# A change to a kernel

A Trainium2 kernel in Tile. Each change is traced through the code before it is run; then its result is given, and at the end why.

## The inputs

From the reference program:

~~~python
D_MODEL = 1024
BATCH = 1
SEQ = 512
DEPTH = 1
HG_HEADS = 4
HG_DK = 128
HG_DV = 128
HG_WIDTH = HG_HEADS * HG_DK
HG_CHUNK = 64
DA_HEADS = 4
DA_HEAD = 64
DA_VDIM = 2 * DA_HEAD
DA_QK_WIDTH = DA_HEADS * 2 * DA_HEAD
DA_WIDTH = DA_HEADS * DA_VDIM
Q_BLOCK = 128
ROPE_THETA = 10000.0
N_GROUPS = 4
EXPERTS_PER_GROUP = 8
N_EXPERTS = N_GROUPS * EXPERTS_PER_GROUP
TOP_K = 2
D_FF_EXPERT = 512
MOE_BLOCK = 128
EPS = 1e-6
IN_COLS = 4 * HG_WIDTH + 2 * DA_QK_WIDTH + DA_WIDTH + 2 * D_MODEL
N_MEM = 256
RMS_EPS = 1e-6
RW_HEADS = 8
RW_HEAD_DIM = 64
RW_WIDTH = RW_HEADS * RW_HEAD_DIM
RW_DECAY_LORA = 64
RW_AAA_LORA = 64
RW_GATE_LORA = 128
RW_GN_EPS = 64e-5
DSA_HEADS = 8
DSA_HEAD_DIM = 64
DSA_WIDTH = DSA_HEADS * DSA_HEAD_DIM
DSA_KV_RANK = 128
IDX_HEADS = 4
IDX_DIM = 64
IDX_TOPK_MAX = 256
X_HEADS = 4
X_HEAD_DIM = 256
X_WIDTH = X_HEADS * X_HEAD_DIM
N_EXPERTS_2 = N_GROUPS * EXPERTS_PER_GROUP
TOP_K_INNER = 2
D_EXPERT = 512
MOE_BLOCK_2 = 256
RW_COLS = sum(RW_SIZES)
def setup_inputs(seed=0):
    out = dict(first_inputs(seed))
    for name, value in second_inputs(seed + 1).items():
        if name != "x":
            out[name + "_2"] = value
    return out
def setup_inputs(seed=0):
    import zlib
    import numpy as np
    out = dict(_drawn_inputs(seed))
    spreads = {}
    factors = {'rw_w2_2': 5.525,
     'rw_a0_2': 3.102,
     'rw_k_k_2': 4.039,
     'rw_k_a_2': 3.235,
     'rw_ln_w_2': 3.67,
     'rw_ln_b_2': 5.35,
     'kv_norm_2': 5.374,
     'b_gate_2': 8.0,
     'norm_cross_2': 6.153,
     'norm_mem_2': 7.185,
     'b_router_g_2': 50.6,
     'b_router_e_2': 31.152,
     'norm_final_2': 7.755,
     'norm_ffn_2': 8.0}
    for name, (base, spread) in spreads.items():
        noise = np.random.default_rng([zlib.crc32(name.encode()), seed]).standard_normal(out[name].shape)
        drawn = base * np.exp(spread * noise) if base else spread * noise
        out[name] = jnp.asarray(drawn.astype(out[name].dtype))
    for name, factor in factors.items():
        out[name] = (out[name] * factor).astype(out[name].dtype)
    return out
~~~

## The kernel

This version passes the check below. Parts that the changes do not touch are left out, as marked.

~~~python
from contextlib import ExitStack
import math
import numpy as np
import concourse.bass as bass
import concourse.tile as tile
from concourse import mybir
import concourse._compat as _compat
def _quiet(msg, *args, **kwargs):
    pass
_compat.warn_once_per_call_stack = _quiet
_compat.log.warn_once_per_call_stack = _quiet
try:
    bass.log.warn_once_per_call_stack = _quiet
except Exception:
    pass
F32 = mybir.dt.float32
F32R = mybir.dt.float32r
BF = mybir.dt.bfloat16
I32 = mybir.dt.int32
U32 = mybir.dt.uint32
AF = mybir.ActivationFunctionType
ALU = mybir.AluOpType
AX = mybir.AxisListType
PSUM = bass.MemoryType.PSUM
T = 512
D = 1024
NEG = -1.0e30
def _slots(w, k0, n0):
    return w[k0 * 128:(k0 + 4) * 128, n0:n0 + 512].reshape(4, 128, 512).transpose(1, 0, 2).reshape(128, 2048)
def _blocks(w, n_list):
    return [_slots(w, k, n) for n in n_list for k in range(0, w.shape[0] // 128, 4)]
def _cols(v):
    return v.reshape(-1, 128).T
def _router(g, wg, we, bg, be):
    w = np.concatenate([g[wg][0], g[we][0]], axis=1)
    w = np.ascontiguousarray(w.reshape(8, 128, 36).transpose(1, 0, 2).reshape(128, 288))
    return w, np.concatenate([g[bg][0], g[be][0]]).reshape(1, 36)
def _experts(w1, w3, w2):
    out = np.empty((32, 6, 128, 4, 512), np.float32)
    for j, w in enumerate((w1, w3)):
        out[:, 2 * j:2 * j + 2] = w.reshape(32, 2, 4, 128, 512).transpose(0, 1, 3, 2, 4)
    out[:, 4:6] = w2.reshape(32, 4, 128, 2, 512).transpose(0, 3, 2, 1, 4)
    return out.reshape(32, 6, 128, 2048)
class Pack:
    def __init__(self):
        self.parts, self.at, self.n = [], {}, 0
    def add(self, name, a):
        self.at[name] = (self.n, a.shape[1])
        self.n += a.shape[1]
        self.parts.append(a)
    def array(self):
        return np.ascontiguousarray(np.concatenate(self.parts, axis=1), dtype=np.float32)
def prep(inp):
    g = {k: np.asarray(v) for k, v in inp.items()}
    A = {}
    A["x"] = np.ascontiguousarray(g["x"].reshape(4, 128, D))
    w = g["w_in"][0]
    order = [2048, 2560, 3072, 512, 0, 1024, 3584, 4096, 1536, 4608, 5120]
    s = _blocks(w, order)
    s += _blocks(g["w_branch_hg"][0], [0, 512])
    s += _blocks(g["w_branch_da"][0], [0, 512])
    s += _blocks(g["w_out"][0], [0, 512])
    A["wd1"] = np.stack(s)
    A["wr1"], A["br1"] = _router(g, "w_router_group", "w_router_expert", "b_router_group", "b_router_expert")
    A["wm1"] = _experts(g["w1"][0], g["w3"][0], g["w2"][0])
    p = Pack()
    p.add("norm_mix", _cols(g["norm_mix"][0]))
    p.add("hg_lb0", _cols(g["hg_lb"][0]))
    p.add("hg_lb1", _cols(g["hg_lb"][1]))
    p.add("hg_out_norm", _cols(g["hg_out_norm"][0]))
    p.add("da_out_norm", _cols(g["da_out_norm"][0]))
    p.add("norm_moe", _cols(g["norm_moe"][0]))
    A["cols1"] = p.array()
    qn, kn = g["da_q_norm"][0], g["da_k_norm"][0]
    sw = lambda v: np.concatenate([v[32:], v[:32]])
    A["rows1"] = np.concatenate([qn, kn, sw(qn), sw(kn), g["da_lambda"][0].reshape(-1)]).reshape(1, -1)
    w = g["w_in_2"][0]
    misc = np.concatenate([w[:, 1536:1792], w[:, 2432:2688]], axis=1)
    s = _blocks(misc, [0])
    ck = np.concatenate([w[:, 2688:2752], w[:, 2688:2752], w[:, 2304:2432], w[:, 2752:2756]], axis=1)
    ck = np.concatenate([ck, np.zeros((D, 252), np.float32)], axis=1)
    s += _blocks(ck, [0])
    s += _blocks(w, [1792, 0, 512, 1024])
    wpb = _blocks(g["w_proj_b_2"][0], [0, 512])
    s += _blocks(w, [2756, 3268, 3780, 4292])
    s += wpb
    s += _blocks(g["w_proj_a_2"][0], [0, 512])
    s += _blocks(g["w_out_2"][0], [0, 512])
    s += _blocks(g["w_ckv_2"][0], [0, 512, 1024, 1536])
    s += _blocks(g["w_cq_2"][0], [0, 512])
    s += _blocks(g["w_co_2"][0], [0, 512])
    A["wd2"] = np.stack(s)
    A["wr2"], A["br2"] = _router(g, "w_router_g_2", "w_router_e_2", "b_router_g_2", "b_router_e_2")
    if "w_e_gate_2" in g:
        A["wm2"] = _experts(g["w_e_gate_2"][0], g["w_e_up_2"][0], g["w_e_down_2"][0])
    p2 = Pack()
    for nm in ("norm_mix_2", "shift_mu_2", "rw_w0_2", "rw_a0_2", "rw_k_k_2", "rw_k_a_2", "rw_ln_w_2", "rw_ln_b_2",
               "b_gate_2", "norm_cross_2", "norm_mem_2", "norm_ffn_2"):
        p2.add(nm, _cols(g[nm][0]))
    p2.add("rw_r_k_2", _cols(g["rw_r_k_2"][0].reshape(-1)))
    A["cols2"] = p2.array()
    A["rows2"] = np.concatenate([g["kv_norm_2"][0], g["norm_final_2"]]).reshape(1, -1)
    A["mem"] = np.ascontiguousarray(g["mem_2"].reshape(2, 128, D))
    A["lora"] = np.concatenate([g["rw_w2_2"][0], g["rw_a2_2"][0]], axis=0)
    A["g2"] = np.ascontiguousarray(g["rw_g2_2"][0])
    wuk = g["w_uk_2"][0].transpose(1, 2, 0).reshape(4, 128, 128).transpose(1, 0, 2).reshape(128, 512)
    A["wukv"] = np.ascontiguousarray(np.concatenate([wuk, g["w_uv_2"][0].reshape(128, 512)], axis=1))
    pos = np.arange(T, dtype=np.float32)
    inv = (10000.0 ** (-np.arange(32, dtype=np.float32) / 32)).astype(np.float32)
    ang = pos[:, None] * inv[None, :]
    cs = np.cos(ang).astype(np.float32)
    sn = np.sin(ang).astype(np.float32)
    rope = np.concatenate([cs, cs, -sn, sn], axis=1)
    A["rope"] = np.ascontiguousarray(rope.reshape(4, 128, 128).transpose(1, 0, 2).reshape(128, 512))
    c = Pack()
    c.add("ident", np.eye(128, dtype=np.float32))
    i64 = np.arange(64)
    c.add("inc64", np.tile((i64[None, :] >= i64[:, None]).astype(np.float32), (2, 1)))
    c.add("reset", np.tile((np.arange(512) % 64 != 0).astype(np.float32)[None], (128, 1)))
    i = np.arange(128)
    c.add("negdiag", np.where(i[None, :] <= i[:, None], 0.0, NEG).astype(np.float32))
    cm = Pack()
    cm.add("iota", np.tile(np.arange(512, dtype=np.float32)[None], (128, 1)))
    cm.add("tri", (i[:, None] < i[None, :]).astype(np.float32))
    cm.add("pidx", i[:, None].astype(np.float32))
    cm.add("m64", np.tile(64.0 * np.arange(1, 8, dtype=np.float32)[None], (128, 1)))
    A["consts"] = c.array()
    A["constsm"] = cm.array()
    c2 = Pack()
    c2.add("bd64", np.kron(np.eye(2, dtype=np.float32), np.ones((64, 64), np.float32)))
    m = np.concatenate([i64[None, :] > i64[:, None], i64[None, :] >= i64[:, None]], axis=1).astype(np.float32)
    c2.add("mgram", np.tile(m, (2, 1)))
    A["consts2"] = c2.array()
    A["_at"] = {"cols1": p.at, "cols2": p2.at, "consts": c.at, "consts2": c2.at, "constsm": cm.at}
    return A
class Net:
    def __init__(self, tc, ins, out, at, dump=None):
        self.tc, self.nc, self.I, self.out, self.at = tc, tc.nc, ins, out, at
        self.dump = dump or {}
        self.es = ExitStack()
    def d(self, name, ap):
        if name in self.dump:
            self.nc.gpsimd.dma_start(self.dump[name], ap)
    def split(self, hi, lo, src, scale=None, lo_eng=None):
        self.nc.scalar.activation(hi, src, AF.Copy)
        (lo_eng or self.nc.vector).tensor_sub(lo, src, hi.bitcast(F32))
    def mm3(self, out, l, r, start, stop):
        nc = self.nc
        nc.tensor.matmul(out, l[0], r[0], start=start, stop=False)
        nc.tensor.matmul(out, l[0], r[1], start=False, stop=False)
        nc.tensor.matmul(out, l[1], r[0], start=False, stop=stop)
    def persistent(self, ring=2):
        tc, nc, es = self.tc, self.nc, self.es
        self.P = es.enter_context(tc.tile_pool(name="persist", bufs=1))
        self.ring = es.enter_context(tc.tile_pool(name="ring", bufs=ring))
        self.ps = es.enter_context(tc.tile_pool(name="ps", bufs=1, space=PSUM))
        P = self.P
        self.acc = P.tile([128, 4, D], F32, name="acc")
        n = sum(v[1] for v in self.at["consts"].values())
        self.cst = P.tile([128, n], F32, name="cst")
        self.dram = es.enter_context(tc.tile_pool(name="dram", bufs=1, space=bass.MemoryType.DRAM))
        self.eps = P.tile([128, 1], F32, name="eps")
        nc.vector.memset(self.eps, 1e-6)
    def c(self, name):
        o, n = self.at["consts"][name]
        return self.cst[:, o:o + n]
    def col(self, t, table, name):
        o, n = self.at[table][name]
        return t[:, o:o + n]
    def bank(self, tag, shape=(128, 512), bufs=1, dt=F32):
        return self.ps.tile(list(shape), dt, name="ps_" + tag, tag=tag, bufs=bufs)
    def _norm_tile(self, x, out, wk, junk=None):
        nc = self.nc
        ss = wk.tile([128, 2], F32, name="nrm_s", bufs=4)
        nc.scalar.activation(out if junk is None else junk, x, AF.Square, accum_out=ss[:, 0:1])
        nc.scalar.activation(ss[:, 1:2], ss[:, 0:1], AF.Sqrt, scale=1.0 / D, bias=self.eps)
        nc.vector.reciprocal(ss[:, 0:1], ss[:, 1:2])
        nc.vector.tensor_scalar(out, x, ss[:, 0:1], None, op0=ALU.mult)
    def _norm_tp(self, xs, gain, hi, lo):
        nc = self.nc
        banks = {}
        w = len(xs) * 128
        for t, x in enumerate(xs):
            for k in range(8):
                if t == 0:
                    banks[k] = self.bank("a", bufs=4) if k < 4 else self.bank("d%d" % (k - 4))
                nc.tensor.transpose(banks[k][:, t * 128:(t + 1) * 128], x[:, k * 128:(k + 1) * 128], self.c("ident"))
        for k in range(8):
            b = banks[k]
            nc.scalar.activation(hi[:, k, :w], b[:, :w], AF.Copy, scale=gain[:, k:k + 1])
            nc.vector.scalar_tensor_tensor(lo[:, k, :w], b[:, :w], gain[:, k:k + 1], hi[:, k, :w].bitcast(F32),
                                           op0=ALU.mult, op1=ALU.subtract)
    def wslot(self, src, pool=None):
        t = (pool or self.ring).tile([128, 4, 512], F32, name="wslot")
        self.nc.sync.dma_start(t, src.rearrange("p (k n) -> p k n", k=4))
        return t
    def plan(self, items, rings):
        assert not getattr(self, "todo", None) and not getattr(self, "ready", None)
        self.todo, self.ready, self.rings, self.turn = list(items), [], rings, 0
    def ahead(self, n, pool=None):
        while self.todo and len(self.ready) < n:
            p = pool or self.rings[self.turn % len(self.rings)]
            self.turn += 1
            self.ready.append(self.wslot(self.todo.pop(0), p))
    def next(self):
        self.ahead(1)
        return self.ready.pop(0)
    def dense(self, nk, act, mode, evac, wk, split_bufs=4, nt=4):
        nc = self.nc
        banks = [self.bank("d%d" % j) for j in range(4 if mode == "T" else nt)]
        for k in range(nk):
            if k % 4 == 0:
                raw = self.next()
            wh = wk.tile([128, 512], F32R, name="wh", bufs=split_bufs)
            wl = wk.tile([128, 512], F32R, name="wl", bufs=split_bufs)
            self.split(wh, wl, raw[:, k % 4, :])
            st, sp = k == 0, k == nk - 1
            ah, al = act[0][:, k, :], act[1][:, k, :]
            for j, b in enumerate(banks):
                c = slice(j * 128, (j + 1) * 128)
                if mode == "T":
                    self.mm3(b[:, :ah.shape[1]], (wh[:, c], wl[:, c]), (ah, al), st, sp)
                else:
                    self.mm3(b, (ah[:, c], al[:, c]), (wh, wl), st, sp)
        for j, b in enumerate(banks):
            evac(j, b)
    def dense1(self, before_out=None):
        tc, nc, I = self.tc, self.nc, self.I
        es = ExitStack()
        A = es.enter_context(tc.tile_pool(name="d1a", bufs=1))
        ex = ExitStack()
        B = ex.enter_context(tc.tile_pool(name="d1b", bufs=1, side="right"))
        wk = es.enter_context(tc.tile_pool(name="d1w", bufs=1))
        k4 = lambda shape: wk.tile(shape, F32, name="k4", bufs=3)
        k2 = lambda shape: wk.tile(shape, F32, name="k2", bufs=8)
        big = lambda tag, shape=(128, 4, 512), dt=F32: B.tile(list(shape), dt, name=tag, tag=tag)
        xin = big("C", (128, 4, D))
        for t in range(4):
            nc.sync.dma_start(xin[:, t, :], I["x"][t])
        nc.scalar.dma_start(self.cst, I["consts"])
        n = sum(v[1] for v in self.at["cols1"].values())
        cols = A.tile([128, n], F32, name="cols1")
        nc.scalar.dma_start(cols, I["cols1"])
        tmp = B.tile([128, 2048], F32, name="I", tag="I")
        rows = tmp[:, 0:512]
        r1 = I["rows1"]
        nc.gpsimd.dma_start(rows, bass.AP(tensor=r1.tensor, offset=r1.offset, ap=[[0, 128], [1, 512]]))
        rope = tmp[:, 512:1024].rearrange("p (t n) -> p t n", t=4)
        nc.gpsimd.dma_start(rope, I["rope"].rearrange("p (t n) -> p t n", t=4))
        col = lambda nm: self.col(cols, "cols1", nm)
        ident = self.c("ident")
        hT = [A.tile([128, 8, 512], F32R, name="hT%d" % i) for i in range(2)]
        for t in range(4):
            self._norm_tile(xin[:, t, :], xin[:, t, :], wk, junk=self.acc[:, t, :])
        self._norm_tp([xin[:, t, :] for t in range(4)], col("norm_mix"), hT[0], hT[1])
        raw = self.acc
        for i in range(2):
            self.dense(8, hT, "N",
                       lambda j, b, i=i: nc.scalar.activation(raw[:, j, i * 512:(i + 1) * 512], b, AF.Copy), wk)
        dv = big("B")
        self.dense(8, hT, "N", lambda j, b: nc.scalar.activation(dv[:, j, :], b, AF.Copy), wk)
        cc = tmp[:, 1024:1536].rearrange("p (t i d) -> p t i d", t=4, i=2)
        sx = tmp[:, 1536:2048].rearrange("p (t i d) -> p t i d", t=4, i=2)
        g4 = rows[:, 0:256].rearrange("p (s i d) -> p s i d", s=2, i=2)
        for i in range(2):
            nc.gpsimd.tensor_mul(cc[:, :, i, :], rope[:, :, 0:64], g4[:, 0, i][:, None, :].broadcast_to([128, 4, 64]))
            nc.gpsimd.tensor_mul(sx[:, :, i, :], rope[:, :, 64:128], g4[:, 1, i][:, None, :].broadcast_to([128, 4, 64]))
        lm = A.tile([128, 8], F32, name="lm")
        lt = k2([128, 2, 64])
        l4 = rows[:, 256:512].rearrange("p (a b d) -> p a b d", a=2, b=2)
        nc.vector.tensor_mul(lt, l4[:, :, 0, :], l4[:, :, 1, :])
        nc.vector.reduce_sum(lm[:, 0:2], lt, axis=AX.X)
        nc.scalar.activation(lm[:, 2:4], lm[:, 0:2], AF.Exp)
        nc.vector.tensor_sub(lm[:, 4:5], lm[:, 3:4], lm[:, 2:3])
        nc.vector.tensor_scalar(lm[:, 5:6], lm[:, 4:5], -(0.8 - 0.6 * math.exp(0.0)), None, op0=ALU.add)
        nlam = lm[:, 5:6]
        lb = A.tile([128, 4, 4], F32, name="lb")
        nc.vector.tensor_max(lb[:, 0, :], col("hg_lb0"), col("hg_lb1"))
        nc.vector.tensor_sub(lb[:, 1, :], col("hg_lb0"), lb[:, 0, :])
        nc.vector.tensor_sub(lb[:, 2, :], col("hg_lb1"), lb[:, 0, :])
        nc.scalar.activation(lb[:, 1:3, :], lb[:, 1:3, :], AF.Exp)
        nc.vector.tensor_add(lb[:, 0, :], lb[:, 1, :], lb[:, 2, :])
        nc.vector.reciprocal(lb[:, 3, :], lb[:, 0, :])
        nc.vector.tensor_mul(lb[:, 0, :], lb[:, 1, :], lb[:, 3, :])
        nc.vector.tensor_scalar(lb[:, 1, :], lb[:, 0, :], -0.5, 0.5, op0=ALU.mult, op1=ALU.add)
        nc.vector.tensor_add(lb[:, 2, :], lb[:, 0, :], lb[:, 1, :])
        gh = A.tile([128, 2], F32, name="gh")
        nc.vector.tensor_scalar(gh[:, 0:1], col("hg_out_norm"), 0.5, None, op0=ALU.mult)
        nc.vector.tensor_scalar(gh[:, 1:2], col("da_out_norm"), 1.0 - (0.8 - 0.6 * math.exp(0.0)), None, op0=ALU.mult)
        ones = A.tile([128, 128], F32, name="ones")
        nc.vector.memset(ones, 1.0)
        dgn = A.tile([128, 128], BF, name="dgn")
        nc.vector.tensor_copy(dgn, self.c("negdiag"))
        idb = A.tile([128, 128], BF, name="idb")
        nc.vector.tensor_copy(idb, ident)
        qkT = big("C", (128, 2, 4, 512))
        ss = A.tile([128, 4, 2, 8], F32, name="da_ss")
# ... lines 298 to 302 left out
        rr = A.tile([128, 4, 2, 8], F32, name="da_rr")
# ... lines 304 to 323 left out
        def out_norm(o, gcol):
            sq = k2([128, 512])
            nc.scalar.activation(sq, o, AF.Square)
            b = self.bank("a", bufs=4)
            nc.tensor.matmul(b, ones, sq, start=True, stop=True)
            r = k2([128, 512])
            nc.scalar.activation(sq, b, AF.Sqrt, scale=1.0 / 128, bias=self.eps)
            nc.vector.reciprocal(r, sq)
            nc.vector.scalar_tensor_tensor(sq, o, gcol, r, op0=ALU.mult, op1=ALU.mult)
            return sq
        yd = big("H", (128, 2, 4, 512), F32R)
        for h in range(4):
            aT = big("I")
            for i in range(4):
                n = (i + 1) * 128
                qs = slice(i * 128, n)
                st = wk.tile([128, 8], F32, name="da_st", bufs=4)
# ... lines 341 to 366 left out
            self.d("o_daT_%d" % h, od)
            self.split(yd[:, 0, h, :], yd[:, 1, h, :], out_norm(od, gh[:, 1:2]))
        th = big("D")
        self.dense(8, hT, "T", lambda j, b: nc.scalar.activation(th[:, j, :], b, AF.Tanh, scale=0.5), wk)
# ... lines 371 to 387 left out
        eend = A.tile([128, 4, 8], F32, name="eend")
# ... lines 389 to 408 left out
        S = wk.tile([128, 4, 128], F32, name="hgS", bufs=3)
        nc.vector.memset(S, 0.0)
        for m in range(4):
# ... lines 412 to 424 left out
            for p in range(2):
# ... lines 426 to 433 left out
                if 2 * m + p < 7:
# ... lines 435 to 437 left out
                    Sn = wk.tile([128, 4, 128], F32, name="hgS", bufs=3)
# ... lines 439 to 441 left out
                    S = Sn
        self.d("o_hgT", oT)
        gt = {}
        def gate(i, tag):
            gt[i] = av[:, (i - 2) * 2048:(i - 1) * 2048].rearrange("p (h t) -> p h t", h=4) if tag is None else big(tag)
            self.dense(8, hT, "T",
                       lambda j, b: nc.scalar.activation(gt[i][:, j, :], b, AF.Tanh, scale=0.5), wk)
# ... lines 449 to 451 left out
        on = {}
        def ev_og(j, b):
            s = k2([128, 512])
            nc.scalar.activation(s, b, AF.Tanh, scale=0.5)
            nc.vector.scalar_tensor_tensor(s, s, 1.0, b, op0=ALU.add, op1=ALU.mult)
            o = out_norm(oT[:, j, :], gh[:, 0:1])
            nc.gpsimd.tensor_mul(s, s, o)
            self.split(yh[:, 0, j, :], yh[:, 1, j, :], s)
        self.dense(8, hT, "T", ev_og, wk)
        gate(2, None)
        gate(3, None)
        mx = [A.tile([128, 8, 512], F32R, name="hT%d" % i, tag="hT%d" % i) for i in range(2)]
# ... lines 464 to 466 left out
            def ev_hg(j, b, i=i):
                nc.vector.scalar_tensor_tensor(m1[i][:, j, :], gt[i][:, j, :], 1.0, b, op0=ALU.add, op1=ALU.mult)
            self.dense(4, yhp, "T", ev_hg, wk)
        for i in range(2):
            def ev_da(j, b, i=i):
                c = 4 * i + j
                t = k2([128, 512])
                nc.vector.scalar_tensor_tensor(t, gt[2 + i][:, j, :], 1.0, b, op0=ALU.add, op1=ALU.mult)
                nc.gpsimd.tensor_add(t, t, m1[i][:, j, :])
                nc.scalar.activation(mx[0][:, c, :], t, AF.Copy, scale=0.5)
                nc.vector.scalar_tensor_tensor(mx[1][:, c, :], t, 0.5, mx[0][:, c, :].bitcast(F32),
                                               op0=ALU.mult, op1=ALU.subtract)
# ... lines 479 to 485 left out
            def ev_o(j, b, i=i):
                a = self.acc[:, j, i * 512:(i + 1) * 512]
                nc.vector.tensor_add(a, a, b)
            self.dense(8, mx, "N", ev_o, wk)
        es.close()
    def moe(self, W, wr_d, br_d, gain, pool_r, extra_at=8, n_ahead=8):
        tc, nc = self.tc, self.nc
        es = ExitStack()
        L = es.enter_context(tc.tile_pool(name="moe", bufs=1))
        acc = self.acc
        n = sum(v[1] for v in self.at["constsm"].values())
        cm = L.tile([128, n], F32, name="cm")
# ... lines 498 to 500 left out
        wr = L.tile([128, 8, 36], F32, name="wr")
        nc.gpsimd.dma_start(wr, wr_d.rearrange("p (k n) -> p k n", k=8))
        br = L.tile([128, 36], F32, name="br")
        nc.gpsimd.dma_start(br, bass.AP(tensor=br_d.tensor, offset=br_d.offset, ap=[[0, 128], [1, 36]]))
        tri = L.tile([128, 128], BF, name="tri")
        nc.vector.tensor_copy(tri, cget("tri"))
        oneb = L.tile([128, 128], BF, name="oneb")
        nc.vector.memset(oneb, 1.0)
        onec = L.tile([128, 2], F32, name="onec")
        nc.vector.memset(onec, 1.0)
        xgs = lambda: L.tile([128, 8, 256], F32, name="xg", bufs=2)
        xs = [L.tile([128, 4, D], F32R, name="xs%d" % i) for i in range(2)]
        rs = L.tile([128, 4, 3], F32, name="rs")
# ... lines 514 to 535 left out
        lg = L.tile([128, 4, 36], F32, name="lg")
        for t in range(4):
            nc.vector.scalar_tensor_tensor(lg[:, t, :], lps[:, t, :], rs[:, t, 2:3], br, op0=ALU.mult, op1=ALU.add)
        g8 = L.tile([128, 4, 8], F32, name="g8")
        nc.vector.memset(g8, -3.0e38)
        nc.vector.tensor_copy(g8[:, :, 0:4], lg[:, :, 0:4])
        mv = L.tile([128, 2, 4, 8], F32, name="mv")
        mi = L.tile([128, 2, 4, 8], U32, name="mi")
        mf = L.tile([128, 4, 4], F32, name="mf")
# ... lines 545 to 548 left out
        ge = L.tile([128, 4, 4], F32, name="ge")
        nc.vector.tensor_tensor(ge, lg[:, :, 0:4], mv[:, 0, :, 0:1].broadcast_to([128, 4, 4]), op=ALU.subtract)
        nc.scalar.activation(ge, ge, AF.Exp)
        gw = L.tile([128, 8, 4], F32, name="gw")
# ... lines 553 to 557 left out
        em = L.tile([128, 4, 32], F32, name="em")
# ... lines 559 to 565 left out
        G = L.tile([128, 4, 2], F32, name="G")
# ... lines 567 to 572 left out
        M = L.tile([128, 4, 2, 32], F32, name="M", tag="s1", bufs=2)
        nc.vector.tensor_tensor(M, iota[:, None, None, 0:32].broadcast_to([128, 4, 2, 32]),
                                mf[:, :, 0:2][:, :, :, None].broadcast_to([128, 4, 2, 32]), op=ALU.is_equal)
        C = L.tile([128, 4, 32], BF, name="C")
# ... lines 577 to 584 left out
        mt = L.tile([128, 4, 2, 32], F32, name="mt", tag="hidT", bufs=2)
        nc.vector.tensor_tensor(mt, M, rps[:, 0:4, None, :].broadcast_to([128, 4, 2, 32]), op=ALU.mult)
        rk = L.tile([128, 3, 4, 2], F32, name="rk")
        nc.vector.reduce_sum(rk[:, 0], mt, axis=AX.X)
        m64 = cget("m64")
        q7 = L.tile([128, 8, 7], F32, name="q7")
# ... lines 591 to 593 left out
        key = L.tile([128, 4, 2], F32, name="key")
        nc.vector.scalar_tensor_tensor(key, mf[:, :, 0:2], 64.0, rk[:, 0], op0=ALU.mult, op1=ALU.add)
        nc.vector.scalar_tensor_tensor(key, rk[:, 1], 1984.0, key, op0=ALU.mult, op1=ALU.add)
        ex = L.tile([128, 4, 32], F32, name="ex")
        e7 = L.tile([128, 32, 16], F32, name="e7", tag="S", bufs=2)
# ... lines 599 to 603 left out
        xt = L.tile([128, 4, 16], F32, name="xt")
# ... lines 605 to 615 left out
        exi = L.tile([128, 17], I32, name="exi")
# ... lines 617 to 619 left out
        gm = [L.tile([128, 4, 32], F32R, name="gm%d" % i) for i in range(2)]
        nc.vector.tensor_add(M[:, :, 0, :], mt[:, :, 0, :], mt[:, :, 1, :])
        self.split(gm[0], gm[1], M[:, :, 0, :])
        krow = L.tile([128, 2, 512], F32, name="krow")
        for j in range(2):
# ... lines 625 to 628 left out
        def gather(oh, n, xg):
            for k in range(8):
                b = self.bank("a", bufs=4)
                for t in range(4):
                    for i in range(2):
                        nc.tensor.matmul(b[:, :n], xs[i][:, t, k * 128:(k + 1) * 128], oh[:, t, :n],
                                         start=(t == 0 and i == 0), stop=(t == 3 and i == 1))
                if k % 2:
                    nc.scalar.activation(xg[:, k, :n], b[:, :n], AF.Copy, scale=gain[:, k:k + 1])
                else:
                    nc.vector.tensor_scalar(xg[:, k, :n], b[:, :n], gain[:, k:k + 1], None, op0=ALU.mult)
        def scat(sid):
            S = L.tile([128, 512], F32R, name="S", bufs=2)
            nc.vector.tensor_scalar(S, krow[:, 0, :], sid, None, op0=ALU.is_equal)
            nc.vector.scalar_tensor_tensor(S, krow[:, 1, :], sid, S.bitcast(F32), op0=ALU.is_equal, op1=ALU.add)
            return S
        def ffn(xg, c0, halves, gcol, S):
# ... lines 646 to 655 left out
            s1 = L.tile([128, 512], F32, name="s1", bufs=2)
# ... lines 657 to 661 left out
            hT = L.tile([128, 4, 128], F32, name="hidT", bufs=2)
            nc.scalar.activation(hT, b, AF.Copy)
            y = [L.tile([128, D], F32R, name="y%d" % i, bufs=2) for i in range(2)]
# ... lines 665 to 681 left out
        def extra():
            io = L.tile([128, 128], F32, name="x_io")
            nc.vector.memset(io, -1.0)
            sid = L.tile([128, 1], F32, name="x_sid")
            nc.vector.memset(sid, -1.0)
            n = nc.values_load(exi[0:1, 16:17], min_val=0, max_val=15)
            with tc.For_i(0, n):
# ... lines 689 to 691 left out
                oh = L.tile([128, 4, 256], F32R, name="oh", bufs=2)
                og = L.tile([128, 2, 128], F32, name="x_og")
# ... lines 694 to 703 left out
                gc = L.tile([128, 1], F32, name="gc", bufs=2)
# ... lines 705 to 708 left out
                def w(i):
                    if i not in ws:
                        ws[i] = self.wslot(W[e, i])
                    return ws[i]
# ... lines 713 to 719 left out
        for p in range(16):
# ... lines 721 to 723 left out
            if p % 2 == 0:
                kq = L.tile([128, 4, 2], F32, name="kq", bufs=2)
                nc.vector.tensor_scalar(kq, key, -128.0 * p, None, op0=ALU.add)
                oh = L.tile([128, 4, 256], F32R, name="oh", bufs=2)
# ... lines 728 to 739 left out
            gc = L.tile([128, 1], F32, name="gc", bufs=2)
            nc.vector.tensor_copy(gc[0:64], b[0:64, 0:1])
            nc.vector.tensor_copy(gc[64:128], b[64:128, 1:2])
            sid = L.tile([128, 1], F32, name="sid", bufs=2)
            nc.vector.tensor_scalar(sid, pidx, 128.0 * p, None, op0=ALU.add)
            S = scat(sid)
            ws = {}
            def half(e):
                def w(i):
                    while (i, e) not in ws:
                        n = len(ws)
                        ws[n // 2, n % 2] = self.next()
                    return ws[i, e]
                return w
            ffn(xg, c0, [half(0), half(1)], gc, S)
        es.close()
    def pairs(self, W):
        return [W[2 * p + e, i] for p in range(16) for i in range(6) for e in range(2)]
    def dense2(self):
        tc, nc, I = self.tc, self.nc, self.I
        es = ExitStack()
        A = es.enter_context(tc.tile_pool(name="d2a", bufs=1))
        wk = es.enter_context(tc.tile_pool(name="d2w", bufs=1))
        k2 = lambda shape, dt=F32: wk.tile(shape, dt, name="k2", bufs=6)
        big = lambda tag, shape=(128, 4, 512), dt=F32: A.tile(list(shape), dt, name=tag, tag=tag)
        ident = self.c("ident")
        n = sum(v[1] for v in self.at["cols2"].values())
        cols = A.tile([128, n], F32, name="cols2")
        nc.scalar.dma_start(cols, I["cols2"])
        col = lambda nm: self.col(cols, "cols2", nm)
        cst2 = A.tile([128, 256], F32, name="cst2")
# ... lines 771 to 775 left out
        g2w = A.tile([128, 512], F32, name="g2w")
# ... lines 777 to 784 left out
        hT = [A.tile([128, 8, 512], F32R, name="hT%d" % i, tag="hT%d" % i) for i in range(2)]
        xd = self.dram.tile([128, 4, D], F32, name="xd")
# ... lines 787 to 791 left out
        cc = A.tile([128, 40], F32, name="cc2")
# ... lines 793 to 796 left out
        nc.vector.tensor_scalar(ha0, col("rw_a0_2"), 0.5, None, op0=ALU.mult)
        nc.vector.tensor_scalar(oka, col("rw_k_a_2"), -1.0, 1.0, op0=ALU.mult, op1=ALU.add)
        hbg = A.tile([128, 16], F32, name="hbg")
        nc.vector.tensor_scalar(hbg, col("b_gate_2"), 0.5, None, op0=ALU.mult)
        dgn = X4[:, 1728:1792].bitcast(BF)
        nc.vector.tensor_copy(dgn, self.c("negdiag"))
        idb = X4[:, 1792:1856].bitcast(BF)
        nc.vector.tensor_copy(idb, ident)
        mu = col("shift_mu_2")
        def shifted(dst, b, j):
            nc.scalar.activation(dst, b, AF.Copy, scale=omu[:, j:j + 1])
            nc.vector.scalar_tensor_tensor(dst[:, 1:512], b[:, 0:511], mu[:, j:j + 1], dst[:, 1:512],
                                           op0=ALU.mult, op1=ALU.add)
        D1 = big("X2", (128, 4096))
        qT = D1[:, 0:2048].rearrange("p (h t) -> p h t", h=4)
        qix = D1[:, 2048:3072].rearrange("p (h t) -> p h t", h=2)
        kix = D1[:, 3072:3584]
        ckw = D1[:, 3584:4096].rearrange("p (t n) -> p t n", t=4)
        wix = A.tile([128, 4, 4], F32, name="wix")
        xl = A.tile([128, 2, 512], F32, name="xl")
        def ev_misc(j, b):
            if j < 2:
                shifted(xl[:, j, :], b, 12 + j)
            else:
                nc.scalar.activation(qix[:, j - 2, :], b, AF.Copy)
        self.dense(8, hT, "T", ev_misc, wk, split_bufs=3)
        bk = self.bank("d0")
        bc = [self.bank("d%d" % j, (128, 132)) for j in range(1, 4)] + [self.bank("a", (128, 132), bufs=4)]
        for k in range(8):
            if k % 4 == 0:
                raw = self.next()
            wh = wk.tile([128, 512], F32R, name="wh", bufs=3)
            wl = wk.tile([128, 512], F32R, name="wl", bufs=3)
            self.split(wh[:, 0:260], wl[:, 0:260], raw[:, k % 4, 0:260])
            st, sp = k == 0, k == 7
            self.mm3(bk, (wh[:, 0:128], wl[:, 0:128]), (hT[0][:, k, :], hT[1][:, k, :]), st, sp)
            for t in range(4):
                c = slice(t * 128, (t + 1) * 128)
                self.mm3(bc[t], (hT[0][:, k, c], hT[1][:, k, c]), (wh[:, 128:260], wl[:, 128:260]), st, sp)
        nc.scalar.activation(kix, bk, AF.Copy)
        for t in range(4):
            nc.scalar.activation(ckw[:, t, :], bc[t][:, 0:128], AF.Copy)
            nc.scalar.activation(wix[:, t, :], bc[t][:, 128:132], AF.Copy, scale=1.0 / 16)
        self.dense(8, hT, "T", lambda j, b: nc.scalar.activation(qT[:, j, :], b, AF.Copy), wk, split_bufs=3)
        rkv = [big("r"), big("k"), big("v")]
        for i in range(3):
            self.dense(8, hT, "T", lambda j, b, i=i: shifted(rkv[i][:, j, :], b, 4 * i + j), wk, split_bufs=3)
        rr, kr, vr = rkv
        cN = X4[:, 0:512].rearrange("p (t n) -> p t n", t=4)
        cT = X4[:, 512:1024]
        bias = X4[:, 1024:1600].bitcast(BF)
        cs = A.tile([128, 2, 4], F32, name="cs")
        sq = k2([128, 512])
        for t in range(4):
            nc.scalar.activation(sq[:, 0:128], ckw[:, t, :], AF.Square, accum_out=cs[:, 0, t:t + 1])
        nc.scalar.activation(cs[:, 0, :], cs[:, 0, :], AF.Sqrt, scale=1.0 / 128, bias=self.eps)
        nc.vector.reciprocal(cs[:, 1, :], cs[:, 0, :])
        for t in range(4):
            nc.vector.scalar_tensor_tensor(cN[:, t, :], ckw[:, t, :], cs[:, 1, t:t + 1], kvn, op0=ALU.mult, op1=ALU.mult)
        b = self.bank("a", bufs=4)
        for t in range(4):
            nc.tensor.transpose(b[:, t * 128:(t + 1) * 128], cN[:, t, :], ident)
        nc.scalar.activation(cT, b, AF.Copy)
        bo = {1: 0, 2: 256, 3: 640}
        for i in range(1, 4):
            n = (i + 1) * 128
            sc = k2([128, 512])
            for h in range(4):
                r = slice((h % 2) * 64, (h % 2) * 64 + 64)
                b = self.bank("a", bufs=4)
                nc.tensor.matmul(b[:, :n], qix[r, h // 2, i * 128:n], kix[r, :n], start=True, stop=True)
                rl = k2([128, 512])
                nc.scalar.activation(rl[:, :n], b[:, :n], AF.Relu)
                if h == 0:
                    nc.vector.tensor_scalar(sc[:, :n], rl[:, :n], wix[:, i, 0:1], 0.0, op0=ALU.mult, op1=ALU.add)
                else:
                    nc.vector.scalar_tensor_tensor(sc[:, :n], rl[:, :n], wix[:, i, h:h + 1], sc[:, :n],
                                                   op0=ALU.mult, op1=ALU.add)
            nc.vector.tensor_add(sc[:, i * 128:n], sc[:, i * 128:n], self.c("negdiag"))
            m8 = wk.tile([128, 8], F32, name="m8", bufs=2)
            for _ in range(16):
                nc.vector.max(m8, sc[:, :n])
                nc.vector.match_replace(sc[:, :n], m8, sc[:, :n], -3.0e38)
            nc.vector.tensor_scalar(bias[:, bo[i]:bo[i] + n], sc[:, :n], -2.0e38, NEG, op0=ALU.is_gt, op1=ALU.mult)
        yb = big("yb", (128, 2, 4, 512), F32R)
        yps = {}
        for h in range(8):
            r = slice((h % 2) * 64, (h % 2) * 64 + 64)
            b = self.bank("a", bufs=4)
            nc.tensor.matmul(b, wuk[r, h // 2, :], qT[r, h // 2, :], start=True, stop=True)
            ql = k2([128, 512])
            nc.scalar.activation(ql, b, AF.Copy, scale=0.125)
            pT = big("pT")
            for i in range(4):
                n = (i + 1) * 128
                qs = slice(i * 128, n)
                b = self.bank("a", bufs=4)
                nc.tensor.matmul(b[:, :n], ql[:, qs], cT[:, :n], start=True, stop=False)
                nc.tensor.matmul(b[:, :n], idb, dgn if i == 0 else bias[:, bo[i]:bo[i] + n], start=False, stop=True)
                st = wk.tile([128, 4], F32, name="st", bufs=4)
                nc.vector.reduce_max(st[:, 0:1], b[:, :n], axis=AX.X)
                nc.vector.tensor_scalar(st[:, 1:2], st[:, 0:1], -1.0, None, op0=ALU.mult)
                pe = k2([128, 512])
                nc.scalar.activation(pe[:, :n], b[:, :n], AF.Exp, bias=st[:, 1:2], accum_out=st[:, 2:3])
                nc.vector.reciprocal(st[:, 3:4], st[:, 2:3])
                nc.vector.tensor_scalar(pe[:, :n], pe[:, :n], st[:, 3:4], None, op0=ALU.mult)
                b = self.bank("a", bufs=4)
                for j in range(i + 1):
                    nc.tensor.transpose(b[:, j * 128:(j + 1) * 128], pe[:, j * 128:(j + 1) * 128], ident)
                nc.scalar.activation(pT[:, :i + 1, qs], b[:, :n].rearrange("p (j q) -> p j q", q=128), AF.Copy)
            b = self.bank("a", bufs=4)
            for j in range(4):
                nc.tensor.matmul(b[:, j * 128:], cN[:, j, :], pT[:, j, j * 128:], start=(j == 0), stop=(j == 3))
            ol = k2([128, 512])
            nc.scalar.activation(ol, b, AF.Copy)
            if h % 2 == 0:
                yps = self.bank("a", bufs=4)
            nc.tensor.matmul(yps[r, :], wuv[:, h * 64:(h + 1) * 64], ol, start=True, stop=True)
            if h % 2:
                self.split(yb[:, 0, h // 2, :], yb[:, 1, h // 2, :], yps)
        AR = self.acc.rearrange("p t n -> p (t n)").rearrange("p (q c s n) -> p q c s n", q=4, c=8, s=2)
        BK = big("X2", (128, 4, 8, 2, 64))
        v4 = lambda t: t.rearrange("p (c t) -> p c t", t=64)
        for p in range(4):
            sq = k2([128, 512])
            nc.scalar.activation(sq, kr[:, p, :], AF.Square, scale=col("rw_k_k_2")[:, p:p + 1])
            b = self.bank("a", bufs=4)
            nc.tensor.matmul(b, bd64, sq, start=True, stop=True)
            nc.scalar.activation(sq, b, AF.Sqrt)
            nc.vector.tensor_scalar(sq, sq, 1e-12, None, op0=ALU.max)
            rn = k2([128, 512])
            nc.vector.reciprocal(rn, sq)
            nc.vector.scalar_tensor_tensor(AR[:, p, :, 0, :], v4(kr[:, p, :]), col("rw_k_k_2")[:, p:p + 1], v4(rn),
                                           op0=ALU.mult, op1=ALU.mult)
        nc.scalar.activation(xl[0:64, 0, :], xl[0:64, 0, :], AF.Tanh)
        nc.scalar.activation(xl[:, 1, :], xl[:, 1, :], AF.Tanh, scale=0.5)
        nc.vector.tensor_scalar(xl[:, 1, :], xl[:, 1, :], 0.5, 0.5, op0=ALU.mult, op1=ALU.add)
        hc = -0.5 * math.exp(-0.5)
        Pc = A.tile([128, 4, 8], F32, name="Pc")
        Vt = big("X4")
        for p in range(4):
            pc = slice(p * 128, (p + 1) * 128)
            b = self.bank("a", bufs=4)
            nc.tensor.matmul(b, lora[0:64, pc], xl[0:64, 0, :], start=True, stop=True)
            ld = k2([128, 512])
            nc.scalar.activation(ld, b, AF.Tanh, scale=0.5, bias=hw0[:, p:p + 1])
            nc.vector.tensor_scalar(ld, ld, hc, hc, op0=ALU.mult, op1=ALU.add)
            b = self.bank("a", bufs=4)
            nc.tensor.matmul(b, lora[64:128, pc], xl[64:128, 0, :], start=True, stop=True)
            aa = k2([128, 512])
            nc.scalar.activation(aa, b, AF.Tanh, scale=0.5, bias=ha0[:, p:p + 1])
            nc.vector.tensor_scalar(aa, aa, 0.5, 0.5, op0=ALU.mult, op1=ALU.add)
            cum = k2([128, 512])
            nc.vector.tensor_tensor_scan(cum, self.c("reset"), ld, 0.0, op0=ALU.mult, op1=ALU.add)
            nc.vector.tensor_sub(ld, cum, ld)
            nc.scalar.activation(ld, ld, AF.Exp)
            kkn = AR[:, p, :, 0, :]
            nc.vector.tensor_tensor(BK[:, p, :, 0, :], kkn, v4(aa), op=ALU.mult)
            nc.vector.scalar_tensor_tensor(kkn, kkn, -1.0, v4(ld), op0=ALU.mult, op1=ALU.mult)
            e = k2([128, 512])
            nc.scalar.activation(e, cum, AF.Exp)
            nc.vector.tensor_copy(Pc[:, p, :], v4(e)[:, :, 63])
            nc.gpsimd.tensor_mul(AR[:, p, :, 1, :], v4(rr[:, p, :]), v4(e))
            nc.scalar.activation(cum, cum, AF.Exp, scale=-1.0)
            nc.vector.tensor_scalar(aa, aa, col("rw_k_a_2")[:, p:p + 1], oka[:, p:p + 1], op0=ALU.mult, op1=ALU.add)
            nc.vector.tensor_mul(aa, aa, kr[:, p, :])
            nc.gpsimd.tensor_mul(BK[:, p, :, 0, :], BK[:, p, :, 0, :], v4(cum))
            nc.vector.tensor_mul(BK[:, p, :, 1, :], v4(aa), v4(cum))
            nc.vector.scalar_tensor_tensor(aa, rr[:, p, :], col("rw_r_k_2")[:, p:p + 1], aa, op0=ALU.mult, op1=ALU.mult)
            b = self.bank("a", (128, 4, 128), bufs=4)
            for m in range(4):
                nc.tensor.transpose(b[:, m, :], vr[:, p, m * 128:(m + 1) * 128], ident)
            nc.scalar.activation(Vt[:, :, pc], b, AF.Copy)
            b = self.bank("a", bufs=4)
            nc.tensor.matmul(b, bd64, aa, start=True, stop=True)
            nc.vector.tensor_mul(vr[:, p, :], vr[:, p, :], b)
        GB = A.tile([128, 4, 8, 128], F32, name="hT0", tag="hT0")
        GK = A.tile([128, 4, 8, 128], F32, name="hT1", tag="hT1")
        sysd = self.dram.tile([128, 32, 32], F32, name="sysd")
        for m in range(4):
            for s, Gx in ((0, GB), (1, GK)):
                bs = [self.bank("a", (128, 4, 128), bufs=4) for _ in range(2)]
                for q in range(4):
                    for hp in range(2):
                        r = slice(hp * 64, hp * 64 + 64)
                        for u in range(2):
                            c = 2 * m + u
                            nc.tensor.matmul(bs[hp][u * 64:u * 64 + 64, q, :], BK[r, q, c, s, :],
                                             AR[r, q, c, :, :].rearrange("p s n -> p (s n)"), start=True, stop=True)
                for hp in range(2):
                    gv = Gx[:, m].rearrange("p (q e) n -> p q e n", e=2)[:, :, hp, :]
                    nc.vector.tensor_tensor(gv, bs[hp], mgram[:, None, :].broadcast_to([128, 4, 128]), op=ALU.mult)
        for u in range(2):
            for e in range(2):
                p0 = u * 64 + e * 32
                s0 = (u * 2 + e) * 32
                for m in range(4):
                    nc.sync.dma_start(sysd[s0 + m * 8:s0 + m * 8 + 8].rearrange("y s t -> s y t"),
                                      GB[p0:p0 + 32, m, :, e * 32:e * 32 + 32])
        BKt = [big("r"), big("k")]
        for p in range(4):
            for s in range(2):
                sp = k2([128, 512])
                nc.vector.tensor_tensor(v4(sp), BK[:, p, :, s, :], Pc[:, p, :, None].broadcast_to([128, 8, 64]), op=ALU.mult)
                b = self.bank("a", (128, 4, 128), bufs=4)
                for m in range(4):
                    nc.tensor.transpose(b[:, m, :], sp[:, m * 128:(m + 1) * 128], ident)
                nc.scalar.activation(BKt[s][:, :, p * 128:(p + 1) * 128], b, AF.Copy)
        LX = big("X2", (128, 3, 32, 32))
        Lsy, Xs = LX[:, 0], LX[:, 1:3]
        nc.sync.dma_start(Lsy, sysd)
        nc.vector.memset(Xs, 0.0)
        nc.vector.memset(Xs[:, 0].rearrange("p t s -> p (t s)")[:, 0:1024:33], 1.0)
        for u in range(31):
            tm = k2([128, 512])
            tv = tm[:, :(31 - u) * (u + 1)].rearrange("p (t s) -> p t s", s=u + 1)
            sh = [128, 31 - u, u + 1]
            nc.vector.tensor_tensor(tv, Lsy[:, u, u + 1:32, None].broadcast_to(sh),
                                    Xs[:, 0, u, None, 0:u + 1].broadcast_to(sh), op=ALU.mult)
            nc.vector.tensor_add(Xs[:, 0, u + 1:32, 0:u + 1], Xs[:, 0, u + 1:32, 0:u + 1], tv)
        nc.vector.tensor_copy(Xs[:, 1], Xs[:, 0].rearrange("p t s -> p s t"))
        xsd = self.dram.tile([128, 2, 32, 32], F32, name="xsd")
        nc.sync.dma_start(xsd, Xs)
        Zs = big("X2", (128, 2, 4, 8, 64))
        Zt, Z = Zs[:, 0], Zs[:, 1]
        nc.gpsimd.memset(Z, 0.0)
        for u in range(2):
            for e in range(2):
                p0 = u * 64 + e * 32
                s0 = (u * 2 + e) * 32
                for m in range(4):
                    for x, Zx in ((0, Zt), (1, Z)):
                        if x == 0 and e == 1:
                            continue
                        nc.sync.dma_start(Zx[p0:p0 + 32, m, :, e * 32:e * 32 + 32],
# ... lines 1032 to 1047 left out
        S = wk.tile([128, 4, 128], F32, name="rwS", bufs=2)
        nc.vector.memset(S, 0.0)
        for c in range(8):
# ... lines 1051 to 1060 left out
            R = k2([128, 8, 64])
# ... lines 1062 to 1065 left out
            U = k2([128, 8, 64])
# ... lines 1067 to 1078 left out
            if c < 7:
# ... lines 1080 to 1084 left out
                Sn = wk.tile([128, 4, 128], F32, name="rwS", bufs=2)
# ... lines 1086 to 1093 left out
                S = Sn
        ya = big("X2", (128, 2, 4, 512), F32R)
        e64 = A.tile([128, 1], F32, name="e64")
        nc.vector.memset(e64, 64e-5)
        for p in range(4):
# ... lines 1099 to 1113 left out
            self.d("y_a_%d" % p, rn)
            self.split(ya[:, 0, p, :], ya[:, 1, p, :], rn)
        gt = []
        for i in range(4):
            gt.append(big("gt%d" % i))
            self.dense(8, hT, "T", lambda j, b, i=i: nc.scalar.activation(
                gt[i][:, j, :], b, AF.Tanh, scale=0.5, bias=hbg[:, 4 * i + j:4 * i + j + 1]), wk, split_bufs=3)
        self.d("y_b", yb)
        m1 = [big("k"), big("v")]
        ybp, yap = (yb[:, 0], yb[:, 1]), (ya[:, 0], ya[:, 1])
        for i in range(2):
            def ev_b(j, b, i=i):
                nc.vector.scalar_tensor_tensor(m1[i][:, j, :], gt[2 + i][:, j, :], 1.0, b, op0=ALU.add, op1=ALU.mult)
            self.dense(4, ybp, "T", ev_b, wk, split_bufs=3)
        mx = [A.tile([128, 8, 512], F32R, name="hT%d" % i, tag="hT%d" % i) for i in range(2)]
        for i in range(2):
            def ev_a(j, b, i=i):
                c = 4 * i + j
                t = k2([128, 512])
                nc.vector.scalar_tensor_tensor(t, gt[i][:, j, :], 1.0, b, op0=ALU.add, op1=ALU.mult)
                nc.gpsimd.tensor_add(t, t, m1[i][:, j, :])
                nc.scalar.activation(mx[0][:, c, :], t, AF.Copy, scale=0.5)
                nc.vector.scalar_tensor_tensor(mx[1][:, c, :], t, 0.5, mx[0][:, c, :].bitcast(F32),
                                               op0=ALU.mult, op1=ALU.subtract)
# ... lines 1138 to 1140 left out
            def ev_o(j, b, i=i):
                a = self.acc[:, j, i * 512:(i + 1) * 512]
                nc.vector.tensor_add(a, a, b)
            self.dense(8, mx, "N", ev_o, wk, split_bufs=3)
        es.close()
    def cross(self):
        tc, nc, I = self.tc, self.nc, self.I
        es = ExitStack()
        A = es.enter_context(tc.tile_pool(name="xa", bufs=1))
        k2 = lambda shape: A.tile(shape, F32, name="k2", bufs=6)
        ident = self.c("ident")
        n = sum(v[1] for v in self.at["cols2"].values())
        cols = A.tile([128, n], F32, name="cols2")
        nc.scalar.dma_start(cols, I["cols2"])
        col = lambda nm: self.col(cols, "cols2", nm)
        mn = A.tile([128, 2, D], F32, name="mn", tag="mn")
        for t in range(2):
            nc.scalar.dma_start(mn[:, t, :], I["mem"][t])
        mT = [A.tile([128, 8, 256], F32R, name="mT%d" % i) for i in range(2)]
# ... lines 1160 to 1162 left out
        kT = A.tile([128, 8, 256], F32, name="kT")
        vM = A.tile([128, 2, D], F32, name="vM")
# ... lines 1165 to 1170 left out
        hT = [A.tile([128, 8, 512], F32R, name="hT%d" % i, tag="hT%d" % i) for i in range(2)]
        qx = A.tile([128, 8, 512], F32, name="qx")
# ... lines 1173 to 1176 left out
        qx = A.tile([128, 8, 512], F32, name="qx")
        for i in range(2):
            self.dense(8, hT, "T", lambda j, b, i=i: nc.scalar.activation(qx[:, 4 * i + j, :], b, AF.Copy), A, split_bufs=4)
        oT = [A.tile([128, 8, 512], F32R, name="hT%d" % i, tag="hT%d" % i) for i in range(2)]
        for h in range(4):
            pT = A.tile([128, 2, 512], F32, name="xpT", bufs=2)
            for i in range(4):
# ... lines 1184 to 1187 left out
                st = A.tile([128, 4], F32, name="st", bufs=4)
# ... lines 1189 to 1198 left out
            for d in range(2):
                b = self.bank("a", bufs=4)
                for m in range(2):
                    nc.tensor.matmul(b, vM[:, m, (2 * h + d) * 128:(2 * h + d + 1) * 128], pT[:, m, :],
                                     start=(m == 0), stop=(m == 1))
                self.split(oT[0][:, 2 * h + d, :], oT[1][:, 2 * h + d, :], b)
        for i in range(2):
            def ev_o(j, b, i=i):
                a = self.acc[:, j, i * 512:(i + 1) * 512]
                nc.vector.tensor_add(a, a, b)
            self.dense(8, oT, "N", ev_o, A, split_bufs=4)
        es.close()
    def final(self):
        tc, nc, I = self.tc, self.nc, self.I
        with tc.tile_pool(name="fin", bufs=1) as A:
            gf = A.tile([128, D], F32, name="gf")
            r2 = I["rows2"]
            nc.gpsimd.dma_start(gf, bass.AP(tensor=r2.tensor, offset=r2.offset + 128, ap=[[0, 128], [1, D]]))
            for t in range(4):
                y = A.tile([128, D], F32, name="y", bufs=2)
                ss = A.tile([128, 2], F32, name="fs", bufs=4)
# ... lines 1220 to 1225 left out
def net(tc, I, out, at, dump=None):
    N = Net(tc, I, out, at, dump)
# ... lines 1228 to 1232 left out
    def before_out():
        r2.append(es.enter_context(tc.tile_pool(name="ring2", bufs=9, side="right")))
# ... lines 1235 to 1237 left out
    with tc.tile_pool(name="g1", bufs=1) as gp:
        o, n = at["cols1"]["norm_moe"]
        g = gp.tile([128, 8], F32, name="g")
# ... lines 1241 to 1247 left out
    r2 = es.enter_context(tc.tile_pool(name="ring2", bufs=5, side="right"))
    N.cross()
    N.d("h2", N.acc)
    r3 = es.enter_context(tc.tile_pool(name="ring3", bufs=4, side="right"))
    N.plan(N.pairs(I["wm2"]), [N.ring] * 2 + [r2] * 5 + [r3] * 4)
    with tc.tile_pool(name="g2", bufs=1) as gp:
        o, n = at["cols2"]["norm_ffn_2"]
        g = gp.tile([128, 8], F32, name="g")
# ... lines 1256 to 1261 left out
_NAMES = ["x", "wd1", "wr1", "br1", "wm1", "cols1", "rows1", "rope", "consts", "constsm", "consts2",
          "wd2", "wr2", "br2", "wm2", "cols2", "rows2", "mem", "lora", "g2", "wukv"]
def kernel(**inputs):
    import concourse.bacc as _bacc
    from concourse.bass_utils import run_bass_kernel_spmd as _run
    A = prep(inputs)
    at = A.pop("_at")
    nc = _bacc.Bacc("TRN2", target_bir_lowering=False, num_devices=1)
    I = {}
    arrays = {}
    for name in _NAMES:
        a = np.ascontiguousarray(A[name])
        arrays["in_%s_dram" % name] = a
        I[name] = nc.dram_tensor("in_%s_dram" % name, a.shape, mybir.dt.from_np(a.dtype), kind="ExternalInput").ap()
    out = nc.dram_tensor("out_0_dram", (4, 128, D), F32, kind="ExternalOutput").ap()
# ... lines 1277 to 1281 left out
~~~

## The check

Each version is built for the chip and then run in the instruction-level simulator with its race detector on. The run must end, and the outputs must be finite and agree with the reference within bounds. A version can fail by a data race, a semaphore race, a deadlock, NaN or inf, wrong values, a read of memory that it has not written, or a refusal by the build. The simulator fills memory that was never written with NaN and refuses most reads of bytes that still belong to an earlier tile. Tile gives a tile its slot at its first write; tiles of one tag take their slots in the order in which the code first writes them, while other ready work may be reordered; a deadlock over slots is found when the kernel is built.

## Change 1, to the kernel above

~~~diff
--- before.py
+++ after.py
@@ -168,6 +168,9 @@
         o, n = self.at[table][name]
         return t[:, o:o + n]
     def bank(self, tag, shape=(128, 512), bufs=1, dt=F32):
+        if tag == "a":
+            self.nbank = (getattr(self, "nbank", -1) + 1) % 4
+            tag, bufs = "a%d" % self.nbank, 1
         return self.ps.tile(list(shape), dt, name="ps_" + tag, tag=tag, bufs=bufs)
     def _norm_tile(self, x, out, wk, junk=None):
         nc = self.nc
@@ -909,11 +912,9 @@
                 nc.tensor.matmul(b[:, j * 128:], cN[:, j, :], pT[:, j, j * 128:], start=(j == 0), stop=(j == 3))
             ol = k2([128, 512])
             nc.scalar.activation(ol, b, AF.Copy)
-            if h % 2 == 0:
-                yps = self.bank("a", bufs=4)
+            yps = self.bank("a", bufs=4)
             nc.tensor.matmul(yps[r, :], wuv[:, h * 64:(h + 1) * 64], ol, start=True, stop=True)
-            if h % 2:
-                self.split(yb[:, 0, h // 2, :], yb[:, 1, h // 2, :], yps)
+            self.split(yb[r, 0, h // 2, :], yb[r, 1, h // 2, :], yps[r])
         AR = self.acc.rearrange("p t n -> p (t n)").rearrange("p (q c s n) -> p q c s n", q=4, c=8, s=2)
         BK = big("X2", (128, 4, 8, 2, 64))
         v4 = lambda t: t.rearrange("p (c t) -> p c t", t=64)
~~~

### Trace

1. The hunks, in order.
- Hunk 1, `bank`: a request for tag `"a"` becomes tag `a0`, `a1`, `a2`, `a3` in strict rotation through `self.nbank`, each with `bufs` 1. It touches every `self.bank("a", ...)` in the kernel and the PSUM pool `ps`.
- Hunk 2, DSA head loop in `dense2`: `yps` is taken for every head instead of every even head; `split` runs per head on partitions `r` of `yb` and `yps`.

2. PSUM space. Before: `d0` to `d3` (4 banks) plus four slots of `a`, 8 in all. After: `d0` to `d3` plus `a0` to `a3`, one bank each, since every PSUM tile is padded to a bank. The printed shapes `(128, 512)`, `(128, 4, 128)` and `(128, 132)` in fp32 are at most 2 KiB per partition. The count stays at 8.

3. The new slot rule. Allocation k must wait for the release of allocation k-4, where the old pool took any free slot. The question: does any `a` tile have a reader that depends on the tile taken four or more allocations later?

4. `_norm_tp`: `banks[k]` for k = 0..3 are four consecutive requests, so four distinct tags, all read after the transposes. No request falls between them; four live tiles fit.

5. `out_norm`: `b` is read once by `AF.Sqrt` before any further request. In `dense2`, `bc[3]` is written over eight k trips while `dense`-style work uses only `d` tags, and it is read into `ckw` and `wix` before the next `a` request. Both lifetimes span one allocation.

6. DSA loop under the old code. Each head requests 1 (`ql`) + 8 (score and transpose for i = 0..3) + 1 (`ol`) = 10 tiles besides `yps`. The old `yps` lived across the odd head's ten requests, which strict rotation could not hold. Hunk 2 removes that long life.

7. DSA loop under the new code, 11 requests per head. With head 0 starting at index c: `ql` c, scores c+1, c+3, c+5, c+7, transposes c+2, c+4, c+6, c+8, `ol` c+9, `yps` c+10. Head 1 starts at c+11; its i = 1 score tile, c+14, shares the tag of `yps` of head 0. Those readers, the Copy and `tensor_sub` in `split`, depend only on the matmul into `yps[r, :]`, which depends on `ol`, all earlier in the code. Heads 3 and 7 repeat this with shifted tags; after h = 7 the `rw_k_k_2` loop takes c+88 onward, each tile read at once. No cycle forms.

8. Written bytes. For h = 0, `r` is 0:64: the matmul writes `yps[0:64, :]` with `start=True, stop=True`, and `split` reads `yps[r]`, the same partitions. For h = 1, `r` is 64:128, written and read alike. The unwritten half of each bank is never read. `yb[r, s, h // 2, :]` over h = 0..7 and s = 0, 1 covers all 128 partitions of all four column groups before `dense(4, ybp, ...)` and `self.d("y_b", yb)`.

9. Legality. The Trainium skill, "TensorE: Matmul & The Clock Gate", states that the output's start partition is the column tile, at 0, 32, 64 or 96; 64 qualifies. `tensor_sub(lo, src, hi.bitcast(F32))` has one PSUM input and one SBUF input, all operands starting at partition 0 or all at 64. The Trainium skill, "VectorE: DVE Perf Modes", ties the hang to two SBUF inputs starting in different quadrants; this instruction has one SBUF input. The writes go to SBUF as 4-byte elements.

10. Ordering around the split. ScalarE reads `yps[r]` and writes `hi`; VectorE reads `yps[r]` and `hi`, so its read follows ScalarE's through the tracked dependency on `hi`. The next writer of that tag waits for the tile's release, which depends on both readers. Neighbours: ScalarE's `ol` copy reads bank c+9, a different tag; VectorE's next `reduce_max` reads c+12.

11. Gram loop: `bs` is two consecutive requests, one tile per row half `hp`, each read by `tensor_tensor` before the next pair. For m = 0, s = 0 the tags are c', c'+1; s = 1 takes c'+2, c'+3; m = 1 reuses the first pair after its release. The two row tiles still write separate banks.

12. `gather` and the printed part of `cross` request a tile, accumulate, and evacuate before the next request.

13. Left out: the DA attention, HGRN and RWKV chunk loops, the router (`lps`, `rps`), `ffn`, `extra` with its `For_i`, and part of `cross`; their bank lifetimes are not printed and are not guessed at.

14. Weighing. On the printed lines the one long-lived `a` tile was `yps`, and hunk 2 shortens it to a single allocation. The riskiest new access is `tensor_sub` reading `yps[64:128]` from a half-written bank, closed by `nc.tensor.matmul(yps[r, :], ...)` writing exactly those partitions. The remaining risk is a slot deadlock from a longer-lived `a` tile in the omitted lines. The forecast is a pass.

Verdict before the run: it passes the check (chance of passing: 62 in 100).

### Result

The version passed the check.

## Why change 1 passed

A near version deadlocked:

~~~text
DeadlockException: Deadlock detected!
Tile rwS_9438 (needed by I-9439, InstMemset from kernel.py::1089) is waiting for a slot of tag 'rwS' (without tag= or offset=, a tile's tag is its name) of pool 'd2w' (bufs=2); all of that tag's slots are held by rwS_9298, rwS_9367.
Tile ps_a3_8027 (needed by I-8028, InstMatmult from kernel.py::897) is waiting for a slot of tag 'a3' of pool 'ps' (bufs=1); all of that tag's slots are held by ps_a3_8007.
Tile wslot_10417 (needed by I-10418, InstDMACopy from kernel.py::198) is waiting for a slot of tag 'wslot' (without tag= or offset=, a tile's tag is its name) of pool 'ring' (bufs=2); all of that tag's slots are held by wslot_10275, wslot_10341.
[cut]
~~~

From that version to this one:

~~~diff
--- before.py
+++ after.py
@@ -913,9 +913,7 @@
             ol = k2([128, 512])
             nc.scalar.activation(ol, b, AF.Copy)
-            if h % 2 == 0:
-                yps = self.bank("a", bufs=4)
+            yps = self.bank("a", bufs=4)
             nc.tensor.matmul(yps[r, :], wuv[:, h * 64:(h + 1) * 64], ol, start=True, stop=True)
-            if h % 2:
-                self.split(yb[:, 0, h // 2, :], yb[:, 1, h // 2, :], yps)
+            self.split(yb[r, 0, h // 2, :], yb[r, 1, h // 2, :], yps[r])
         AR = self.acc.rearrange("p t n -> p (t n)").rearrange("p (q c s n) -> p q c s n", q=4, c=8, s=2)
         BK = big("X2", (128, 4, 8, 2, 64))
~~~

The weak place is `yps`. With `bank` turning tag `"a"` into `a0` to `a3` at `bufs` 1, request k cannot be written until request k-4 is released, which needs all its readers. This rule comes from the code; the message confirms it ("pool 'ps' (bufs=1)").

In the near version `yps` is taken at an even head and read by `split` only at the end of the odd head, ten requests later. The fourth of those, the odd head's i = 1 score tile, has the same tag. Its matmul waits for `yps` to be released, the release waits for `split`, and `split` waits for the odd head's matmul from `ol`, which needs that score. The message shows `ps_a3_8027`, needed by the matmul I-8028, waiting on `ps_a3_8007`; counting back from the diff's line numbers, `kernel.py::897` is the score matmul `nc.tensor.matmul(b[:, :n], ql[:, qs], cT[:, :n], start=True, stop=False)`, and `yps` is the only tile in that loop whose reader comes after the score tile four requests later. The `rwS` and `wslot` waits are likely downstream. The original kernel held the same `yps` lines safely because `bufs=4` left three slots free to rotate around it.

Here `yps = self.bank("a", bufs=4)` runs every head and `self.split(yb[r, 0, h // 2, :], yb[r, 1, h // 2, :], yps[r])` follows at once, reading only the 64 partitions just written. Its readers depend on nothing requested later. On a chip: not run.

The trace in hindsight. Steps 6 and 7 decided it: the old `yps` outlived ten requests, the new one is read before the next, and c+14 shares the tag of c+10. No numbered count is false. Step 13 declined to judge the left-out loops, and step 14's "one long-lived `a` tile" covered printed lines only; the pass settles that no omitted `a` tile deadlocks under the rotation, and that the half-bank `split` builds and reads no unwritten bytes in the simulator.

To carry over. When a pooled tag with n slots becomes n single-slot tags in fixed rotation, count for each tile the requests between its first write and its last reader; a reader that depends on the tile n requests later deadlocks the build.
